# A change to a kernel

A Trainium2 kernel in raw Bass. Each change is traced through the code before it is run; then its result is given, and at the end why.

## The inputs

From the reference program:

~~~python
D_MODEL = 1024
BATCH = 1
SEQ = 512
DEPTH = 2
N_META = 16
MIX_WIDTH = D_MODEL
POOL_WIDTH = MIX_WIDTH // 2
POOL_GROUPS = 4
POOL_GROUP_DIM = POOL_WIDTH // POOL_GROUPS
POOL_WINDOWS = (2, 4, 8, 16)
GLA_WIDTH = MIX_WIDTH - POOL_WIDTH
GLA_HEADS = 4
GLA_KEY_WIDTH = GLA_WIDTH // 2
GLA_DK = GLA_KEY_WIDTH // GLA_HEADS
GLA_DV = GLA_WIDTH // GLA_HEADS
GLA_GATE_RANK = 16
GLA_GATE_TEMP = 16.0
GLA_CHUNK = 64
GLA_PAD = GLA_CHUNK - N_META
D_FF = 2816
IN_PROJ_COLS = POOL_WIDTH + 2 * GLA_KEY_WIDTH + 2 * GLA_WIDTH + GLA_GATE_RANK
DEEPNORM_ALPHA = (2.0 * DEPTH) ** 0.25
DEEPNORM_BETA = (8.0 * DEPTH) ** -0.25
LN_EPS = 1e-5
RMS_EPS = 1e-6
kernel_name = "hymba_pool_gla_macaron_deepnorm"
_drawn_inputs = setup_inputs
def setup_inputs(seed: int = 0) -> dict:
    key = jax.random.key(seed)
    ks = jax.random.split(key, 24)
    f32 = jnp.float32
    def nrm(k, shape, scale):
        return jax.random.normal(k, shape, f32) * scale
    L = DEPTH
    return {
        "x": nrm(ks[0], (BATCH, SEQ, D_MODEL), 1.0),
        "meta_tokens": nrm(ks[1], (N_META, D_MODEL), 1.0),
        "ffn1_w_gate": nrm(ks[2], (L, D_MODEL, D_FF), D_MODEL ** -0.5),
        "ffn1_w_up": nrm(ks[3], (L, D_MODEL, D_FF), D_MODEL ** -0.5),
        "ffn1_w_down": nrm(ks[4], (L, D_FF, D_MODEL), DEEPNORM_BETA * D_FF ** -0.5),
        "ln1_g": 1.0 + nrm(ks[5], (L, D_MODEL), 0.02),
        "ln1_b": nrm(ks[6], (L, D_MODEL), 0.02),
        "w_in": nrm(ks[7], (L, D_MODEL, IN_PROJ_COLS), D_MODEL ** -0.5),
        "w_gate_up": nrm(ks[8], (L, GLA_GATE_RANK, GLA_KEY_WIDTH), GLA_GATE_RANK ** -0.5),
        "b_gate": nrm(ks[9], (L, GLA_KEY_WIDTH), 0.1),
        "w_pool": nrm(ks[10], (L, POOL_GROUPS, POOL_GROUP_DIM, POOL_GROUP_DIM), POOL_GROUP_DIM ** -0.5),
        "pool_scale": 1.0 + nrm(ks[11], (L, POOL_WIDTH), 0.1),
        "gla_norm_g": 1.0 + nrm(ks[12], (L, GLA_WIDTH), 0.02),
        "w_out": nrm(ks[13], (L, MIX_WIDTH, D_MODEL), DEEPNORM_BETA * MIX_WIDTH ** -0.5),
        "ln2_g": 1.0 + nrm(ks[14], (L, D_MODEL), 0.02),
        "ln2_b": nrm(ks[15], (L, D_MODEL), 0.02),
        "ffn2_w_gate": nrm(ks[16], (L, D_MODEL, D_FF), D_MODEL ** -0.5),
        "ffn2_w_up": nrm(ks[17], (L, D_MODEL, D_FF), D_MODEL ** -0.5),
        "ffn2_w_down": nrm(ks[18], (L, D_FF, D_MODEL), DEEPNORM_BETA * D_FF ** -0.5),
        "ln3_g": 1.0 + nrm(ks[19], (L, D_MODEL), 0.02),
        "ln3_b": nrm(ks[20], (L, D_MODEL), 0.02),
    }
def setup_inputs(seed=0):
    import zlib
    import numpy as np
    out = dict(_drawn_inputs(seed))
    spreads = {}
    factors = {'b_gate': 6.077, 'gla_norm_g': 8.0}
    for name, (base, spread) in spreads.items():
        noise = np.random.default_rng([zlib.crc32(name.encode()), seed]).standard_normal(out[name].shape)
        drawn = base * np.exp(spread * noise) if base else spread * noise
        out[name] = __import__('jax').numpy.asarray(drawn.astype(out[name].dtype))
    for name, factor in factors.items():
        out[name] = (out[name] * factor).astype(out[name].dtype)
    return out
~~~

## The kernel

This version passes the check below. Parts that the changes do not touch are left out, as marked.

~~~python
from contextlib import ExitStack
import concourse.bass as bass
from concourse import mybir
F32 = mybir.dt.float32
F32R = mybir.dt.float32r
I32 = mybir.dt.int32
ALU = mybir.AluOpType
ACT = mybir.ActivationFunctionType
P = 128
D = 1024
SEQ = 512
DEPTH = 2
META = 16
T = SEQ + META
HALF = T // 2
KC = D // P
FF = 2816
MT = FF // P
PHASES = ((0, 8), (8, 8), (16, 6))
POOL_W = 512
GROUPS = 4
KEY_W = 256
HEADS = 4
DK = 64
DV = 128
RANK = 16
GATE_TEMP = 16.0
WINDOWS = (2, 4, 8, 16)
ALPHA = (2.0 * DEPTH) ** 0.25
LN_EPS = 1e-5
RMS_EPS = 1e-6
SLOTS = 4
RAWS = 2
TILES = 8
PIECE = TILES * P
CH = 128
NCH = SEQ // CH
TAIL = NCH * CH
LEVELS = (64, 32, 16, 8, 4, 2, 1)
FFN_PIECES = 2 * MT + len(PHASES) * KC
MIX_IN = 16
MIX_OUT = 8
LAYER_PIECES = 2 * FFN_PIECES + MIX_IN + MIX_OUT
IN_TILES = (4, 5, 6, 7, 8, 9, 10, 11, 0, 1, 2, 3, 12, 13, 14, 15)
C_LN = 0
C_BG = 48
C_PS = 50
C_GN = 54
C_WP = 64
C_GU = C_WP + GROUPS * P
C_GL = C_GU + KEY_W
C_ALL = C_GL + KC * RANK
STREAM = 36
DVE_MIX = 0
GROUPS_ORDER = ([("q", 0), ("q", 1), ("k", 0), ("k", 1)] + [("v", h) for h in range(4)]
# ... lines 56 to 58 left out
def gate_piece(l, f, m):
    phase = max(p for p, (m0, _) in enumerate(PHASES) if m0 <= m)
    return l * LAYER_PIECES + (f * (FFN_PIECES + MIX_IN + MIX_OUT) + 2 * m + KC * phase + 1)
def down_piece(l, f, p, mo):
    return l * LAYER_PIECES + (f * (FFN_PIECES + MIX_IN + MIX_OUT) + 2 * sum(PHASES[p]) + KC * p + mo + 1)
def stream_ready(l, idx):
    kind, n = GROUPS_ORDER[idx]
    if kind == "w":
        return "pw_acc", l * 4 + (n + 1)
    if kind in "pg":
        done = 4 * (kind == "g") + n // 2
        if n % 2 == 0:
            return "out_acc", l * 8 + (done + 1)
        return "piece_done", l * LAYER_PIECES + (FFN_PIECES + MIX_IN + done + 1)
    base = {"q": 0, "k": 2, "v": 4, "u": 8, "r": 12}[kind]
    return "piece_done", l * LAYER_PIECES + (FFN_PIECES + base + n + 1)
def build(nc, x_t, stream, params, out_t):
    ctx = ExitStack()
    with ctx:
        def sb(name, shape, dt=F32, where=ctx):
            return where.enter_context(nc.sbuf_tensor(name, shape, dt))
        def sem(name):
            return ctx.enter_context(nc.semaphore(name))
        raw = sb("raw", [P, RAWS, PIECE])
        w_hi = sb("w_hi", [P, SLOTS, PIECE], F32R)
        w_lo = sb("w_lo", [P, SLOTS, PIECE], F32R)
        X = sb("X", [P, KC, T])
        x_hi = sb("x_hi", [P, KC, T], F32R)
        x_lo = sb("x_lo", [P, KC, T], F32R)
        par = sb("par", [P, C_ALL])
        ones_mean = sb("ones_mean", [P, P])
        ones_rms = sb("ones_rms", [P, P])
        ident = sb("ident", [P, P])
        ident_mask = sb("ident_mask", [P, P], I32)
        level_mask = sb("level_mask", [P, len(LEVELS), CH // 2], I32)
        chunk_mask = sb("chunk_mask", [P, T])
        inv_count = sb("inv_count", [P, META])
        warm = sb("warm", [P, 2])
        rms_eps = sb("rms_eps", [P, 1])
        acc_a = sb("acc_a", [P, HEADS, NCH, CH])
        acc_t = sb("acc_t", [META, HEADS, META])
        with ExitStack() as s1:
            sum_x = sb("sum_x", [P, T], F32, s1)
            sum_sq = sb("sum_sq", [P, T], F32, s1)
            sq = sb("sq", [P, 2, T], F32, s1)
            mean_sq = sb("mean_sq", [P, T], F32, s1)
            var = sb("var", [P, T], F32, s1)
            rstd = sb("rstd", [P, T], F32, s1)
            mean = sb("mean", [P, T], F32, s1)
            xhat = sb("xhat", [P, 2, T], F32, s1)
        with ExitStack() as s2:
            ex = sb("ex", [P, 4, T], F32, s2)
            kt = sb("kt", [P, 2, 2, T], F32, s2)
            qt = sb("qt", [P, 2, 2, HALF], F32, s2)
# ... lines 113 to 133 left out
        PS = [ctx.enter_context(nc.psum_tensor(f"PS{i}", [P, 2, 512], F32)) for i in range(4)]
        def pair(i):
            return PS[i][:, :, 0:HALF]
        def halves(ap):
            return ap.rearrange("p (a b) -> p a b", a=2)
        names = """par_loaded consts consts_dve masks raw_hi split_done piece_done out_stored setup row_sync
            silu_done prod_done h_hi_done h_lo_done down_evac
            resid_done sq_done s1_done s2_done mean_acc msq_acc mean_sq_done var_done std_done rstd_done mean_done
            centered xhat_done x_hi_done x_full_done x_lo_done warm_done
            pw_acc out_acc qkv_evac u_evac w_evac sr_evac wop_evac glr_acc glr_done z_acc zb_done abs_done en_done
            ln_done b_step b_done arg_step arg_done exp_done qe_done kdec_done ktqt_step ktqt_done lev_acc lev_evac
            diag_acc diag_evac tdiag_acc tdiag_evac vtr_acc v_tok_done v_tail_done ktr_acc kd_tok_done
            u_acc s_step s_done pool_step pool_done wsplit_step o_acc o_done osq_done ms_acc rms_std o_step o_fin
            o_hi_done o_lo_done acc_zero""".split()
        S = {n: sem(n) for n in names}
# ... lines 149 to 151 left out
        LN_PER = 3
        def wait_stream(eng, l, idx):
            name, value = stream_ready(l, idx)
            eng.wait_ge(S[name], value)
        @block.sync
        def _(sp):
            for n in range(RAWS):
                sp.dma_start(raw[:, n, :], stream[0, n]).then_inc(raw_full[n], 16)
            with sp.Fori(1, (DEPTH * LAYER_PIECES + SLOTS) // RAWS) as i:
                for n in range(RAWS):
                    sp.wait_ge(S["split_done"], i * RAWS + (n - RAWS + 1))
                    sp.dma_start(raw[:, n, :], stream[i, n]).then_inc(raw_full[n], 16)
            for k in range(KC):
                sp.wait_ge(S["x_full_done"], DEPTH * LN_PER * KC - KC + k + 1)
                sp.dma_start(out_t[k * P:(k + 1) * P, :], X[:, k, META:T]).then_inc(S["out_stored"], 16)
            sp.wait_ge(S["out_stored"], 16 * KC)
        @block.gpsimd
        def _(pool):
            def split(slot, done):
                pool.wait_ge(S["raw_hi"], done)
                nc.gpsimd.tensor_tensor(w_lo[:, slot, :], raw[:, slot % RAWS, :], w_hi[:, slot, :].bitcast(F32),
                                        ALU.subtract).then_inc(S["split_done"], 1)
# ... lines 174 to 184 left out
            for i, s in enumerate(LEVELS):
# ... lines 186 to 194 left out
                pool.wait_ge(S["consts"], n)
            nc.gpsimd.memset(acc_t[:, :, :], 0.0).then_inc(S["masks"], 1)
            with pool.Fori(1, DEPTH * LAYER_PIECES // SLOTS + 1) as i:
                for n in range(SLOTS):
                    split(n, i * SLOTS + (n + 1))
        @block.tensor
        def _(pe):
            def tile_products(ps, slot, t, k, rhs_hi, rhs_lo, first, last, half):
                hi = w_hi[:, slot, t * P:(t + 1) * P]
                lo = w_lo[:, slot, t * P:(t + 1) * P]
                tok = slice(half * HALF, (half + 1) * HALF)
                o = PS[ps][:, half, 0:HALF]
                nc.tensor.matmul(o, hi, rhs_hi[:, k, tok], start=first, stop=False)
                nc.tensor.matmul(o, hi, rhs_lo[:, k, tok], start=False, stop=False)
                return nc.tensor.matmul(o, lo, rhs_hi[:, k, tok], start=False, stop=last)
            def chunk_products(LN, k, n):
                pe.wait_ge(S["x_hi_done"], LN * KC + (k + 1))
                hi = [w_hi[:, j, k * P:(k + 1) * P] for j in range(n)]
                lo = [w_lo[:, j, k * P:(k + 1) * P] for j in range(n)]
                for j in range(n):
                    for half in range(2):
                        tok = slice(half * HALF, (half + 1) * HALF)
                        nc.tensor.matmul(PS[j][:, half, 0:HALF], hi[j], x_hi[:, k, tok], start=k == 0, stop=False)
                        nc.tensor.matmul(PS[j][:, half, 0:HALF], lo[j], x_hi[:, k, tok], start=False, stop=False)
                pe.wait_ge(S["x_lo_done"], LN * KC + (k + 1))
                for j in range(n):
                    for half in range(2):
                        tok = slice(half * HALF, (half + 1) * HALF)
                        m = nc.tensor.matmul(PS[j][:, half, 0:HALF], hi[j], x_lo[:, k, tok], start=False,
                                             stop=k == KC - 1)
                    if k == KC - 1:
                        m.then_inc(S["piece_done"], 1)
            def product(ps, slot, rhs_hi, rhs_lo, n, t0=0, k0=0):
                for k in range(n):
                    for half in range(2):
                        m = tile_products(ps, slot, t0 + k, k0 + k, rhs_hi, rhs_lo, k == 0, k == n - 1, half)
                return m
            def ffn(l, f):
                F22, FP, FD = l * 44 + 22 * f, l * LAYER_PIECES + f * (FFN_PIECES + MIX_IN + MIX_OUT), \
                    l * 32 + 16 * f
                LN = l * LN_PER + 2 * f
                piece = 0
                for p, (m0, nm) in enumerate(PHASES):
                    last_phase = p == len(PHASES) - 1
                    prev = 16 * 0
                    def gate_up(i, first, base):
                        for j in range(4):
                            m = i * 2 + (m0 + j // 2)
                            pe.wait_ge(S["split_done"], FP + i * 4 + (base + j + 1))
                            if not first:
                                pe.wait_ge(S["silu_done" if j % 2 == 0 else "prod_done"], F22 + m - 1)
                            elif p > 0:
                                pe.wait_ge(S["down_evac"], FD + (8 * (p - 1) + 4 + j + 1))
                            product(j, j, x_hi, x_lo, KC).then_inc(S["piece_done"], 1)
                    if p == 0:
                        for j in range(3):
                            pe.wait_ge(S["split_done"], FP + (j + 1))
                        for k in range(KC):
                            chunk_products(LN, k, 3)
                        pe.wait_ge(S["split_done"], FP + 4)
                        product(3, 3, x_hi, x_lo, KC).then_inc(S["piece_done"], 1)
                    else:
                        gate_up(0, True, piece)
                    with pe.Fori(1, nm // 2) as i:
                        gate_up(i, False, piece)
                    piece += 2 * nm
                    for mo in range(KC):
                        j = mo % 4
                        pe.wait_ge(S["split_done"], FP + (piece + mo + 1))
                        if mo < 4:
                            pe.wait_ge(S["silu_done" if j % 2 == 0 else "prod_done"],
                                       F22 + (m0 + nm - 1 + mo // 2))
                        elif last_phase:
                            pe.wait_ge(S["resid_done"], LN * KC + (mo - 3))
                        else:
                            pe.wait_ge(S["down_evac"], FD + (8 * p + mo - 3))
                        for k in range(nm):
                            if mo == 0:
                                pe.wait_ge(S["h_lo_done"], F22 + (m0 + k + 1))
                            for half in range(2):
                                m = tile_products(j, (piece + mo) % 4, k, k, h_hi, h_lo, k == 0, k == nm - 1, half)
                        m.then_inc(S["piece_done"], 1)
                    piece += KC
            def ln_stats(LN):
                def sums(ps, parts):
                    for n, part in enumerate(parts):
                        for half in range(2):
                            m = nc.tensor.matmul(PS[ps][:, half, 0:HALF], ones_mean[:, :],
                                                 part[:, half * HALF:(half + 1) * HALF], start=n == 0, stop=n == 1)
                        yield m
                pe.wait_ge(S["s1_done"], LN * 6 + 6)
                mean = sums(0, (sum_x, X[:, KC - 1, :]))
                next(mean)
                pe.wait_ge(S["s2_done"], LN * 6 + 6)
                msq = sums(1, (sum_sq, sq[:, (KC - 1) % 2, :]))
                next(msq)
                pe.wait_ge(S["resid_done"], LN * KC + KC)
                next(mean).then_inc(S["mean_acc"], 1)
                pe.wait_ge(S["sq_done"], LN * KC + KC)
                next(msq).then_inc(S["msq_acc"], 1)
            def group_free(l, idx):
                kind, n = GROUPS_ORDER[idx]
                at = {"q": ("qkv_evac", 8, n), "k": ("qkv_evac", 8, 2 + n), "v": ("qkv_evac", 8, 4 + n),
                      "u": ("u_evac", 4, n), "w": ("w_evac", 4, n), "r": ("sr_evac", 4, n),
                      "p": ("wop_evac", 8, n)}.get(kind)
                if kind == "g":
                    pe.wait_ge(S["resid_done"], l * 24 + (8 + n + 1))
                else:
                    pe.wait_ge(S[at[0]], l * at[1] + (at[2] + 1))
            def mixer(l):
                FP = l * LAYER_PIECES + FFN_PIECES
                LN = l * LN_PER + 1
                for j in range(2):
                    pe.wait_ge(S["split_done"], FP + (j + 1))
                pe.wait_ge(S["par_loaded"], l * 16 + 16)
                for k in range(KC):
                    chunk_products(LN, k, 2)
                    for half in range(2):
                        m = nc.tensor.matmul(PS[2][0:RANK, half, 0:HALF], par[:, C_GL + k * RANK:C_GL + (k + 1) * RANK],
                                             X[:, k, half * HALF:(half + 1) * HALF], start=k == 0, stop=k == KC - 1)
                m.then_inc(S["glr_acc"], 1)
                pieces = [2]
                def project(idx):
                    pe.wait_ge(S["split_done"], FP + (pieces[0] + 1))
                    group_free(l, idx - 2)
                    product(idx % 2, pieces[0] % 4, x_hi, x_lo, KC).then_inc(S["piece_done"], 1)
                    pieces[0] += 1
                def pool_product(idx, g):
                    pe.wait_ge(S["pool_done"], l * 4 + (g + 1))
                    group_free(l, idx - 2)
                    for half in range(2):
                        m = nc.tensor.matmul(PS[idx % 2][:, half, 0:HALF], par[:, C_WP + g * P:C_WP + (g + 1) * P],
                                             ft[:, g % 2, half * HALF:(half + 1) * HALF], start=True, stop=True)
                    m.then_inc(S["pw_acc"], 1)
                def gate_logits():
                    pe.wait_ge(S["glr_done"], l + 1)
                    for t in range(2):
                        for half in range(2):
                            m = nc.tensor.matmul(PS[2 + t][:, half, 0:HALF],
                                                 par[0:RANK, C_GU + t * P:C_GU + (t + 1) * P],
                                                 glr[:, half * HALF:(half + 1) * HALF], start=True, stop=True)
                        m.then_inc(S["z_acc"], 1)
                def rows(h):
                    return slice((h % 2) * DK, (h % 2 + 1) * DK)
                def even_tails(product):
                    product(0)
                    product(2).then_inc(S["row_sync"], 1)
                def odd_tails(product):
                    product(1)
                    return product(3)
                def diagonal():
                    pe.wait_ge(S["qkv_evac"], l * 8 + 4)
                    pe.wait_ge(S["zb_done"], l * 2 + 2)
                    for h in range(HEADS):
                        for c in range(NCH):
                            tok = slice(c * CH, (c + 1) * CH)
                            m = nc.tensor.matmul(PS[2 + h % 2][:, h // 2, tok], qk[rows(h), 2 + h // 2, tok],
                                                 qk[rows(h), h // 2, tok], start=True, stop=True)
                    m.then_inc(S["diag_acc"], 1)
                def tail_diagonal(h):
                    return nc.tensor.matmul(PS[3][0:META, 0, place(h) * META:(place(h) + 1) * META],
                                            qk[rows(h), 2 + h // 2, TAIL:T], qk[rows(h), h // 2, TAIL:T],
                                            start=True, stop=True)
                def v_transpose(h):
                    pe.wait_ge(S["qkv_evac"], l * 8 + (4 + h + 1))
                    if h > 0:
                        pe.wait_ge(S["v_tok_done"], l * 4 + h)
                        pe.wait_ge(S["v_tail_done"], l * 4 + h)
                    for c in range(NCH):
                        nc.tensor.transpose(PS[3][:, 1, c * CH:(c + 1) * CH], ft[:, h % 2, c * CH:(c + 1) * CH], ident[:, :])
                    nc.tensor.transpose(PS[3][0:META, 0, 256:256 + DV], ft[:, h % 2, TAIL:T],
                                        ident[:, :]).then_inc(S["vtr_acc"], 1)
                def k_transpose(t):
                    pe.wait_ge(S["kdec_done"], l + 1)
                    if t == 0:
                        pe.wait_ge(S["v_tok_done"], l * 4 + 4)
                    else:
                        pe.wait_ge(S["kd_tok_done"], l * 2 + 1)
                    for c in range(NCH):
                        m = nc.tensor.transpose(PS[3][:, 1, c * CH:(c + 1) * CH], kdec[:, t, c * CH:(c + 1) * CH], ident[:, :])
                    m.then_inc(S["ktr_acc"], 1)
# ... lines 376 to 385 left out
                    def tail_level(h):
                        return nc.tensor.matmul(PS[3][0:META, 0, place(h) * 8:(place(h) + 1) * 8],
                                                kt[rows(h), i % 2, h // 2, TAIL:T], qt[rows(h), i % 2, h // 2, 256:264],
                                                start=True, stop=True)
# ... lines 390 to 401 left out
                def chunk_updates(t):
                    pe.wait_ge(S["kd_tok_done"], l * 2 + 2)
                    if t == 1:
                        pe.wait_ge(S["s_done"], l * 2 + 1)
                    pe.wait_ge(S["consts_dve"], 1)
                    for h in (2 * t, 2 * t + 1):
                        for c in range(NCH):
                            m = nc.tensor.matmul(PS[3][rows(h), 1, c * DV:(c + 1) * DV], kd_tok[:, t, c, rows(h)],
                                                 v_tok[:, h, c, :], start=True, stop=True)
                    m.then_inc(S["u_acc"], 1)
# ... lines 412 to 428 left out
                def rms(h):
                    pe.wait_ge(S["osq_done"], l * 4 + (h + 1))
                    if h < 2:
                        pe.wait_ge(S["o_done"], l * 4 + (h + 3))
                    else:
                        pe.wait_ge(S["rms_std"], l * 4 + (h - 1))
                    for half in range(2):
                        m = nc.tensor.matmul(PS[2 + h % 2][:, half, 0:HALF], ones_rms[:, :],
                                             ex[:, h, half * HALF:(half + 1) * HALF], start=True, stop=True)
                    m.then_inc(S["ms_acc"], 1)
                def out_product(idx, mo, part, rhs_hi, rhs_lo):
                    piece = MIX_IN + part * 4 + mo // 2
                    if mo % 2 == 0:
                        pe.wait_ge(S["split_done"], FP + (piece + 1))
                    group_free(l, idx - 2)
                    m = product(idx % 2, piece % 4, rhs_hi, rhs_lo, 4, 4 * (mo % 2))
                    m.then_inc(S["out_acc" if mo % 2 == 0 else "piece_done"], 1)
# ... lines 446 to 492 left out
                    if mo in (1, 3):
                        rms(mo - 1)
                        rms(mo)
                pe.wait_ge(S["o_lo_done"], l * 4 + 4)
                for mo in range(8):
                    out_product(28 + mo, mo, 1, x_hi, x_lo)
            pe.wait_ge(S["masks"], 1)
            pe.wait_ge(S["consts_dve"], 1)
            with pe.Fori(0, DEPTH) as l:
                ffn(l, 0)
                ln_stats(l * LN_PER)
                mixer(l)
                ln_stats(l * LN_PER + 1)
                ffn(l, 1)
                ln_stats(l * LN_PER + 2)
        @block.scalar
        def _(act):
            def ffn(l, f):
                F22 = l * 44 + 22 * f
                n = f * (FFN_PIECES + MIX_IN + MIX_OUT)
                for m in range(MT):
                    phase = max(p for p, (m0, _) in enumerate(PHASES) if m0 <= m)
                    act.wait_ge(S["piece_done"], gate_piece(l, f, m))
                    nc.scalar.activation(halves(silu[:, :]), pair(2 * (m % 2)), ACT.Silu).then_inc(S["silu_done"], 1)
                    high(l, n + SLOTS)
                    act.wait_ge(S["prod_done"], F22 + (m + 1))
                    nc.scalar.activation(h_hi[:, m - PHASES[phase][0], :], prod[:, :], ACT.Copy).then_inc(S["h_hi_done"], 1)
                    high(l, n + 1 + SLOTS)
                    n += 2
                    if m == sum(PHASES[phase]) - 1 and m < MT - 1:
                        for mo in range(KC):
                            high(l, n + SLOTS)
                            n += 1
                squares(l, 2 * f, n, 1)
            def high(l, n):
                act.wait_ge(S["piece_done"], l * LAYER_PIECES + (n - SLOTS + 1))
                act.wait_ge(raw_full[n % RAWS], l * (16 * LAYER_PIECES // RAWS) + 16 * (n // RAWS + 1))
                nc.scalar.activation(w_hi[:, n % SLOTS, :], raw[:, n % RAWS, :], ACT.Copy).then_inc(S["raw_hi"], 1)
            def squares(l, r, n, per_piece):
                LN = l * LN_PER + r
                nc.scalar.activation(warm[:, 1:2], warm[:, 0:1], ACT.Sqrt).then_inc(S["warm_done"], 1)
                for k in range(KC):
                    act.wait_ge(S["resid_done"], LN * KC + (k + 1))
                    if k >= 2:
                        act.wait_ge(S["s2_done"], LN * 6 + max(k - 2, 1))
                    nc.scalar.activation(sq[:, k % 2, :], X[:, k, :], ACT.Square).then_inc(S["sq_done"], 1)
                    if (k + 1) % per_piece == 0 and k < KC - 1:
                        high(l, n + SLOTS)
                        n += 1
            def norm(l, r, n):
                LN = l * LN_PER + r
                act.wait_ge(S["var_done"], LN + 1)
                nc.scalar.activation(mean_sq[:, :], var[:, :], ACT.Sqrt).then_inc(S["std_done"], 1)
                high(l, n + SLOTS)
                g = C_LN + 16 * r
                for k in range(KC):
                    act.wait_ge(S["xhat_done"], LN * KC + (k + 1))
                    nc.scalar.activation(x_hi[:, k, :], xhat[:, k % 2, :], ACT.Identity, bias=par[:, g + 8 + k:g + 9 + k],
                                         scale=par[:, g + k:g + k + 1]).then_inc(S["x_hi_done"], 1)
                    nc.scalar.activation(X[:, k, :], xhat[:, k % 2, :], ACT.Identity, bias=par[:, g + 8 + k:g + 9 + k],
                                         scale=par[:, g + k:g + k + 1]).then_inc(S["x_full_done"], 1)
            def mixer(l):
                def evac(idx, out, scale=1.0):
                    wait_stream(act, l, idx)
                    nc.scalar.activation(halves(out), pair(idx % 2), ACT.Copy, scale=scale).then_inc(S["qkv_evac"], 1)
                def exp_of(i):
                    act.wait_ge(S["arg_done"], l * 8 + (i + 2))
                    e = ex[:, 2 * (i % 2):2 * (i % 2) + 2, :] if LEVELS[i] <= META // 2 else \
                        ex[:, 2 * (i % 2):2 * (i % 2) + 2, 0:SEQ]
                    nc.scalar.activation(e, e, ACT.Exp, scale=1.0 / GATE_TEMP).then_inc(S["exp_done"], 1)
                def v_to_tokens(h):
                    act.wait_ge(S["vtr_acc"], l * 4 + (h + 1))
                    nc.scalar.activation(v_tok[:, h, :, :].rearrange("p c d -> p (c d)"), PS[3][:, 1, :],
                                         ACT.Copy).then_inc(S["v_tok_done"], 1)
                def k_to_tokens(t):
                    act.wait_ge(S["ktr_acc"], l * 2 + (t + 1))
                    nc.scalar.activation(kd_tok[:, t, :, :].rearrange("p c d -> p (c d)"), PS[3][:, 1, :],
                                         ACT.Copy).then_inc(S["kd_tok_done"], 1)
# ... lines 571 to 624 left out
                def rms_std(h):
                    act.wait_ge(S["ms_acc"], l * 4 + (h + 1))
                    nc.scalar.activation(halves(ex[:, h, :]), pair(2 + h % 2), ACT.Sqrt,
                                         bias=rms_eps[:, :]).then_inc(S["rms_std"], 1)
                def o_high(h):
                    act.wait_ge(S["o_fin"], l * 4 + (h + 1))
                    nc.scalar.activation(x_hi[:, h, :], qk[:, h, :], ACT.Copy).then_inc(S["o_hi_done"], 1)
# ... lines 632 to 644 left out
            for k in range(KC):
                act.dma_start(X[:, k, :], x_t[k * P:(k + 1) * P, :]).then_inc(x_loaded[k], 16)
            act.dma_start(par[:, :], params[0]).then_inc(S["par_loaded"], 16)
            for n in range(SLOTS):
                act.wait_ge(raw_full[n % RAWS], 16 * (n // RAWS + 1))
                nc.scalar.activation(w_hi[:, n, :], raw[:, n % RAWS, :], ACT.Copy).then_inc(S["raw_hi"], 1)
                for k in ((0, 1, 2), (3, 4), (5, 6), (7,))[n]:
                    act.wait_ge(x_loaded[k], 16)
                    nc.scalar.activation(x_hi[:, k, :], X[:, k, :], ACT.Copy).then_inc(S["x_hi_done"], 1)
            act.wait_ge(S["consts_dve"], 1)
            act.wait_ge(S["par_loaded"], 16)
            with act.Fori(0, DEPTH) as l:
                ffn(l, 0)
                norm(l, 0, FFN_PIECES - 1)
                mixer(l)
                norm(l, 1, FFN_PIECES + MIX_IN + MIX_OUT - 1)
                ffn(l, 1)
                norm(l, 2, LAYER_PIECES - 1)
                act.wait_ge(S["x_full_done"], l * 24 + 24)
                act.dma_start(par[:, :], params[l + 1]).then_inc(S["par_loaded"], 16)
                act.wait_ge(S["par_loaded"], l * 16 + 32)
        @block.vector
        def _(dve):
            V = nc.vector
            def ffn(l, f):
                F22 = l * 44 + 22 * f
                down = 0
                FD = l * 48 + 24 * f
                for p, (m0, nm) in enumerate(PHASES):
                    for m in range(m0, m0 + nm):
                        dve.wait_ge(S["silu_done"], F22 + (m + 1))
                        dve.wait_ge(S["piece_done"], gate_piece(l, f, m) + 1)
                        if m > 0:
                            dve.wait_ge(S["h_lo_done"], F22 + m)
                        V.scalar_tensor_tensor(out=halves(prod[:, :]), in0=pair(2 * (m % 2) + 1), scalar=0.5,
                                               in1=halves(silu[:, :]), op0=ALU.mult, op1=ALU.mult).then_inc(S["prod_done"], 1)
                        dve.wait_ge(S["h_hi_done"], F22 + (m + 1))
                        V.tensor_tensor(h_lo[:, m - m0, :], prod[:, :], h_hi[:, m - m0, :].bitcast(F32),
                                        ALU.subtract).then_inc(S["h_lo_done"], 1)
                    if p == len(PHASES) - 1:
                        resid(l * LN_PER + 2 * f, lambda mo: ("piece_done", down_piece(l, f, p, mo)), 4)
                        break
                    for mo in range(KC):
                        dve.wait_ge(S["piece_done"], down_piece(l, f, p, mo))
                        if p == 0:
                            V.scalar_tensor_tensor(out=halves(X[:, mo, :]), in0=halves(X[:, mo, :]), scalar=ALPHA,
                                                   in1=pair(mo % 4), op0=ALU.mult, op1=ALU.add).then_inc(S["down_evac"], 1)
                        else:
                            dve.wait_ge(S["down_evac"], l * 32 + 16 * f + 8)
                            V.tensor_tensor(halves(X[:, mo, :]), halves(X[:, mo, :]), pair(mo % 4),
                                            ALU.add).then_inc(S["down_evac"], 1)
            def resid(LN, ready, pairs):
                def add_square(k):
                    dve.wait_ge(S["sq_done"], LN * KC + (k + 1))
                    if k == 1:
                        V.tensor_tensor(sum_sq[:, :], sq[:, 0, :], sq[:, 1, :], ALU.add).then_inc(S["s2_done"], 1)
                    elif k > 1:
                        dve.wait_ge(S["s2_done"], LN * 6 + (k - 1))
                        V.tensor_tensor(sum_sq[:, :], sum_sq[:, :], sq[:, k % 2, :], ALU.add).then_inc(S["s2_done"], 1)
                for mo in range(KC):
                    name, value = ready(mo)
                    dve.wait_ge(S[name], value)
                    V.tensor_tensor(halves(X[:, mo, :]), halves(X[:, mo, :]), pair(mo % pairs),
                                    ALU.add).then_inc(S["resid_done"], 1)
                    if mo >= 1:
                        add_square(mo - 1)
                    if 1 <= mo < KC - 1:
                        dve.wait_ge(S["resid_done"], LN * KC + (mo + 1))
                        if mo > 1:
                            dve.wait_ge(S["s1_done"], LN * 6 + (mo - 1))
                        V.tensor_tensor(sum_x[:, :], X[:, 0, :] if mo == 1 else sum_x[:, :], X[:, mo, :],
                                        ALU.add).then_inc(S["s1_done"], 1)
            def norm(LN):
                dve.wait_ge(S["mean_acc"], LN + 1)
                V.tensor_copy(halves(mean[:, :]), pair(0)).then_inc(S["mean_done"], 1)
                dve.wait_ge(S["mean_done"], LN + 1)
                V.tensor_tensor(mean_sq[:, :], mean[:, :], mean[:, :], ALU.mult).then_inc(S["mean_sq_done"], 1)
                dve.wait_ge(S["mean_sq_done"], LN + 1)
                dve.wait_ge(S["msq_acc"], LN + 1)
                V.scalar_tensor_tensor(out=halves(var[:, :]), in0=pair(1), scalar=LN_EPS, in1=halves(mean_sq[:, :]),
                                       op0=ALU.add, op1=ALU.subtract).then_inc(S["var_done"], 1)
                def center(k):
                    V.tensor_tensor(xhat[:, k % 2, :], X[:, k, :], mean[:, :], ALU.subtract).then_inc(S["centered"], 1)
                def lo(k):
                    dve.wait_ge(S["x_full_done"], LN * KC + (k + 1))
                    V.tensor_tensor(x_lo[:, k, :], X[:, k, :], x_hi[:, k, :].bitcast(F32),
                                    ALU.subtract).then_inc(S["x_lo_done"], 1)
                center(0)
                center(1)
                dve.wait_ge(S["std_done"], LN + 1)
                V.reciprocal(rstd[:, :], mean_sq[:, :]).then_inc(S["rstd_done"], 1)
                dve.wait_ge(S["rstd_done"], LN + 1)
                for k in range(KC):
                    dve.wait_ge(S["centered"], LN * KC + (k + 1))
                    V.tensor_tensor(xhat[:, k % 2, :], xhat[:, k % 2, :], rstd[:, :], ALU.mult).then_inc(S["xhat_done"], 1)
                    if k >= 1:
                        lo(k - 1)
                        if k < KC - 1:
                            center(k + 1)
                lo(KC - 1)
            def mixer(l):
                pair_exp = [ex[:, 0:2, :], ex[:, 2:4, :]]
                steps = {"pool": 0, "kq": 0, "arg": 0}
                def step(name, total, ins):
                    steps[name] = steps.get(name, 0) + 1
                    ins.then_inc(S[name], 1)
                    dve.wait_ge(S[name], l * total + steps[name])
                dve.wait_ge(S["glr_acc"], l + 1)
                V.tensor_copy(halves(glr[:, :]), PS[2][0:RANK, :, 0:HALF]).then_inc(S["glr_done"], 1)
                V.memset(acc_a[:, :, :, :], 0.0).then_inc(S["acc_zero"], 1)
                dve.wait_ge(S["zb_done"], l * 2 + 2)
                V.scalar_tensor_tensor(out=ex[:, 0:2, :], in0=bcum[:, :, :], scalar=-1.0, in1=bcum[:, :, :],
                                       op0=ALU.mult, op1=ALU.max).then_inc(S["abs_done"], 1)
                dve.wait_ge(S["ln_done"], l + 1)
                step("b_step", 2, V.scalar_tensor_tensor(out=bcum[:, :, :], in0=bcum[:, :, :], scalar=0.0,
# ... lines 760 to 765 left out
                def chunks(ap, n=CH, upto=SEQ):
                    return ap[:, :, 0:upto].rearrange("p t (c i) -> p t c i", i=n)
# ... lines 768 to 823 left out
                def v_tail_copy(h):
                    dve.wait_ge(S["vtr_acc"], l * 4 + (h + 1))
                    V.tensor_copy(v_tail[:, h, :], PS[3][0:META, 0, 256:256 + DV]).then_inc(S["v_tail_done"], 1)
# ... lines 827 to 846 left out
                def pool_out(g, idx):
                    wait_stream(dve, l, idx)
                    ps_scale = par[:, C_PS + g:C_PS + g + 1]
                    V.tensor_scalar(halves(yp_hi[:, g, :]), pair(idx % 2), ps_scale, None, ALU.mult).then_inc(S["wsplit_step"], 1)
                    V.tensor_scalar(halves(win[:, 0, :]), pair(idx % 2), ps_scale, None, ALU.mult).then_inc(S["wsplit_step"], 1)
                    dve.wait_ge(S["wsplit_step"], l * 8 + (2 * g + 2))
                    V.tensor_tensor(yp_lo[:, g, :], win[:, 0, :], yp_hi[:, g, :].bitcast(F32),
                                    ALU.subtract).then_inc(S["w_evac"], 1)
                    dve.wait_ge(S["masks"], 1)
                    dve.wait_ge(S["w_evac"], l * 4 + (g + 1))
                def states(t):
                    dve.wait_ge(S["u_acc"], l * 2 + (t + 1))
                    step("s_step", 6, V.tensor_copy(state[:, t, 0, :], PS[3][:, 1, 0:DV]))
                    for c in range(1, NCH):
                        x = V.scalar_tensor_tensor(out=state[:, t, c, :], in0=state[:, t, c - 1, :],
                                                   scalar=elast[:, t, c:c + 1], in1=PS[3][:, 1, c * DV:(c + 1) * DV],
                                                   op0=ALU.mult, op1=ALU.add)
                        if c < NCH - 1:
                            step("s_step", 6, x)
                    x.then_inc(S["s_done"], 1)
                def take_o(h):
                    dve.wait_ge(S["o_acc"], l * 4 + (h + 1))
                    V.tensor_copy(qk[:, h, 0:SEQ], PS[2 + h % 2][:, 0, :]).then_inc(S["arg_step"], 1)
                    V.tensor_copy(qk[:, h, TAIL:T], PS[2 + h % 2][:, 1, 0:META]).then_inc(S["o_done"], 1)
                def finish_o(h):
                    dve.wait_ge(S["rms_std"], l * 4 + (h + 1))
                    step("o_step", 8, V.reciprocal(ex[:, h, :], ex[:, h, :]))
                    step("o_step", 8, V.tensor_tensor(qk[:, h, :], qk[:, h, :], ex[:, h, :], ALU.mult))
                    V.scalar_tensor_tensor(out=qk[:, h, :], in0=qk[:, h, :], scalar=par[:, C_GN + h:C_GN + h + 1],
                                           in1=s_r[:, h, :], op0=ALU.mult, op1=ALU.mult).then_inc(S["o_fin"], 1)
                def split_o(h):
                    dve.wait_ge(S["o_hi_done"], l * 4 + (h + 1))
                    V.tensor_tensor(x_lo[:, h, :], qk[:, h, :], x_hi[:, h, :].bitcast(F32),
                                    ALU.subtract).then_inc(S["o_lo_done"], 1)
                def take_pool_part(mo):
                    idx = 20 + mo
                    wait_stream(dve, l, idx)
                    V.scalar_tensor_tensor(out=halves(X[:, mo, :]), in0=halves(X[:, mo, :]), scalar=ALPHA,
                                           in1=pair(idx % 2), op0=ALU.mult, op1=ALU.add).then_inc(S["wop_evac"], 1)
# ... lines 886 to 962 left out
            for c in range(1, NCH + 1):
                V.memset(chunk_mask[:, c * CH:c * CH + 1], 0.0)
            V.memset(chunk_mask[:, 0:1], 0.0).then_inc(S["consts_dve"], 1)
            for k in range(KC):
                dve.wait_ge(S["x_hi_done"], k + 1)
                V.tensor_tensor(x_lo[:, k, :], X[:, k, :], x_hi[:, k, :].bitcast(F32),
                                ALU.subtract).then_inc(S["x_lo_done"], 1)
            dve.wait_ge(S["masks"], 1)
            dve.wait_ge(S["consts_dve"], 1)
            with dve.Fori(0, DEPTH) as l:
                ffn(l, 0)
                norm(l * LN_PER)
                mixer(l)
                norm(l * LN_PER + 1)
                ffn(l, 1)
                norm(l * LN_PER + 2)
def place(h):
    return 2 * (h % 2) + h // 2
def tiles(w):
    k, m = w.shape
    return w.reshape(k // 128, 128, m // 128, 128).transpose(2, 1, 0, 3)
def kernel(x, meta_tokens, ffn1_w_gate, ffn1_w_up, ffn1_w_down, ln1_g, ln1_b, w_in, w_gate_up, b_gate, w_pool,
# ... lines 985 to 988 left out
    A = np.asarray
# ... lines 990 to 1025 left out
    aps = [nc.dram_tensor(name, a.shape, F32, kind="ExternalInput").ap() for name, a in arrays.items()]
    out = nc.dram_tensor("out_t", (D, SEQ), F32, kind="ExternalOutput").ap()
# ... lines 1028 to 1031 left out
~~~

## The check

Each version is built for the chip and then run in the instruction-level simulator with its race detector on. The run must end, and the outputs must be finite and agree with the reference within bounds. A version can fail by a data race, a semaphore race, a deadlock, NaN or inf, wrong values, a read of memory that it has not written, or a refusal by the build. The simulator fills memory that was never written with NaN and refuses most reads of bytes that still belong to an earlier tile. The race detector takes semaphore waits and drains, with what follows from them, as order. Queue order serves between TensorE's matmuls and transposes, except in the row-tile case below; on another engine it does not order a compute instruction's write after an earlier compute instruction's read, whatever the distance. It also counts as data races, when nothing orders them, two engines on one PSUM bank and 32-partition quadrant, reads included; two matmuls from different row tiles of one tiling mode into one bank and quadrant; and two Pool instructions in which different Q7 cores both read or both write the same 16 partitions, the cores being counted from each operand's start partition. A wait on an engine's compute instruction covers its earlier compute instructions. Most reads of SBUF or PSUM bytes last written under another tensor's name are refused, padding included.

## Change 1, to the kernel above

~~~diff
--- before.py
+++ after.py
@@ -37,6 +37,8 @@
 NCH = SEQ // CH
 TAIL = NCH * CH
 LEVELS = (64, 32, 16, 8, 4, 2, 1)
+STAT_N = 6
+STAT = T // STAT_N
 FFN_PIECES = 2 * MT + len(PHASES) * KC
 MIX_IN = 16
 MIX_OUT = 8
@@ -86,7 +88,12 @@
         x_hi = sb("x_hi", [P, KC, T], F32R)
         x_lo = sb("x_lo", [P, KC, T], F32R)
         par = sb("par", [P, C_ALL])
-        ones_mean = sb("ones_mean", [P, P])
+        ones_mean = sb("ones_mean", [P, 1])
+        col_mean = sb("col_mean", [P, STAT_N])
+        col_mean_sq = sb("col_mean_sq", [P, STAT_N])
+        col_var = sb("col_var", [P, STAT_N])
+        col_std = sb("col_std", [P, STAT_N])
+        col_rstd = sb("col_rstd", [P, STAT_N])
         ones_rms = sb("ones_rms", [P, P])
         ident = sb("ident", [P, P])
         ident_mask = sb("ident_mask", [P, P], I32)
@@ -101,9 +108,6 @@
             sum_x = sb("sum_x", [P, T], F32, s1)
             sum_sq = sb("sum_sq", [P, T], F32, s1)
             sq = sb("sq", [P, 2, T], F32, s1)
-            mean_sq = sb("mean_sq", [P, T], F32, s1)
-            var = sb("var", [P, T], F32, s1)
-            rstd = sb("rstd", [P, T], F32, s1)
             mean = sb("mean", [P, T], F32, s1)
             xhat = sb("xhat", [P, 2, T], F32, s1)
         with ExitStack() as s2:
@@ -139,6 +143,7 @@
         names = """par_loaded consts consts_dve masks raw_hi split_done piece_done out_stored setup row_sync
             silu_done prod_done h_hi_done h_lo_done down_evac
             resid_done sq_done s1_done s2_done mean_acc msq_acc mean_sq_done var_done std_done rstd_done mean_done
+            mean_copied mean_spread rstd_spread
             centered xhat_done x_hi_done x_full_done x_lo_done warm_done
             pw_acc out_acc qkv_evac u_evac w_evac sr_evac wop_evac glr_acc glr_done z_acc zb_done abs_done en_done
             ln_done b_step b_done arg_step arg_done exp_done qe_done kdec_done ktqt_step ktqt_done lev_acc lev_evac
@@ -207,11 +212,13 @@
                 nc.tensor.matmul(o, hi, rhs_hi[:, k, tok], start=first, stop=False)
                 nc.tensor.matmul(o, hi, rhs_lo[:, k, tok], start=False, stop=False)
                 return nc.tensor.matmul(o, lo, rhs_hi[:, k, tok], start=False, stop=last)
-            def chunk_products(LN, k, n):
+            def chunk_products(LN, k, n, pieces):
                 pe.wait_ge(S["x_hi_done"], LN * KC + (k + 1))
                 hi = [w_hi[:, j, k * P:(k + 1) * P] for j in range(n)]
                 lo = [w_lo[:, j, k * P:(k + 1) * P] for j in range(n)]
                 for j in range(n):
+                    if k == 0:
+                        pe.wait_ge(S["split_done"], pieces + (j + 1))
                     for half in range(2):
                         tok = slice(half * HALF, (half + 1) * HALF)
                         nc.tensor.matmul(PS[j][:, half, 0:HALF], hi[j], x_hi[:, k, tok], start=k == 0, stop=False)
@@ -236,7 +243,6 @@
                 piece = 0
                 for p, (m0, nm) in enumerate(PHASES):
                     last_phase = p == len(PHASES) - 1
-                    prev = 16 * 0
                     def gate_up(i, first, base):
                         for j in range(4):
                             m = i * 2 + (m0 + j // 2)
@@ -247,10 +253,8 @@
                                 pe.wait_ge(S["down_evac"], FD + (8 * (p - 1) + 4 + j + 1))
                             product(j, j, x_hi, x_lo, KC).then_inc(S["piece_done"], 1)
                     if p == 0:
-                        for j in range(3):
-                            pe.wait_ge(S["split_done"], FP + (j + 1))
                         for k in range(KC):
-                            chunk_products(LN, k, 3)
+                            chunk_products(LN, k, 3, FP)
                         pe.wait_ge(S["split_done"], FP + 4)
                         product(3, 3, x_hi, x_lo, KC).then_inc(S["piece_done"], 1)
                     else:
@@ -276,22 +280,31 @@
                         m.then_inc(S["piece_done"], 1)
                     piece += KC
             def ln_stats(LN):
-                def sums(ps, parts):
-                    for n, part in enumerate(parts):
-                        for half in range(2):
-                            m = nc.tensor.matmul(PS[ps][:, half, 0:HALF], ones_mean[:, :],
-                                                 part[:, half * HALF:(half + 1) * HALF], start=n == 0, stop=n == 1)
-                        yield m
+                def sums(bank, parts):
+                    for c in range(STAT_N):
+                        for n, part in enumerate(parts):
+                            m = nc.tensor.matmul(PS[0][0:STAT, bank, c:c + 1], part[:, c * STAT:(c + 1) * STAT],
+                                                 ones_mean[:, :], start=n == 0, stop=n == len(parts) - 1)
+                    return m
+                def spread(ps, col):
+                    for c in range(STAT_N):
+                        half, at = divmod(c * STAT, HALF)
+                        m = nc.tensor.matmul(PS[ps][:, half, at:at + STAT],
+                                             col[0:STAT, c:c + 1].to_broadcast([STAT, P]),
+                                             ident[0:STAT, 0:STAT], start=True, stop=True)
+                    return m
+                pe.wait_ge(S["masks"], 1)
+                pe.wait_ge(S["consts_dve"], 1)
                 pe.wait_ge(S["s1_done"], LN * 6 + 6)
-                mean = sums(0, (sum_x, X[:, KC - 1, :]))
-                next(mean)
+                pe.wait_ge(S["resid_done"], LN * KC + KC)
+                sums(0, (sum_x, X[:, KC - 1, :])).then_inc(S["mean_acc"], 1)
                 pe.wait_ge(S["s2_done"], LN * 6 + 6)
-                msq = sums(1, (sum_sq, sq[:, (KC - 1) % 2, :]))
-                next(msq)
-                pe.wait_ge(S["resid_done"], LN * KC + KC)
-                next(mean).then_inc(S["mean_acc"], 1)
                 pe.wait_ge(S["sq_done"], LN * KC + KC)
-                next(msq).then_inc(S["msq_acc"], 1)
+                sums(1, (sum_sq, sq[:, (KC - 1) % 2, :])).then_inc(S["msq_acc"], 1)
+                pe.wait_ge(S["mean_done"], LN + 1)
+                spread(1, col_mean).then_inc(S["mean_spread"], 1)
+                pe.wait_ge(S["rstd_done"], LN + 1)
+                spread(3, col_rstd).then_inc(S["rstd_spread"], 1)
             def group_free(l, idx):
                 kind, n = GROUPS_ORDER[idx]
                 at = {"q": ("qkv_evac", 8, n), "k": ("qkv_evac", 8, 2 + n), "v": ("qkv_evac", 8, 4 + n),
@@ -304,11 +317,9 @@
             def mixer(l):
                 FP = l * LAYER_PIECES + FFN_PIECES
                 LN = l * LN_PER + 1
-                for j in range(2):
-                    pe.wait_ge(S["split_done"], FP + (j + 1))
                 pe.wait_ge(S["par_loaded"], l * 16 + 16)
                 for k in range(KC):
-                    chunk_products(LN, k, 2)
+                    chunk_products(LN, k, 2, FP)
                     for half in range(2):
                         m = nc.tensor.matmul(PS[2][0:RANK, half, 0:HALF], par[:, C_GL + k * RANK:C_GL + (k + 1) * RANK],
                                              X[:, k, half * HALF:(half + 1) * HALF], start=k == 0, stop=k == KC - 1)
@@ -496,8 +507,6 @@
                 pe.wait_ge(S["o_lo_done"], l * 4 + 4)
                 for mo in range(8):
                     out_product(28 + mo, mo, 1, x_hi, x_lo)
-            pe.wait_ge(S["masks"], 1)
-            pe.wait_ge(S["consts_dve"], 1)
             with pe.Fori(0, DEPTH) as l:
                 ffn(l, 0)
                 ln_stats(l * LN_PER)
@@ -530,6 +539,7 @@
                 nc.scalar.activation(w_hi[:, n % SLOTS, :], raw[:, n % RAWS, :], ACT.Copy).then_inc(S["raw_hi"], 1)
             def squares(l, r, n, per_piece):
                 LN = l * LN_PER + r
+                act.wait_ge(S["consts_dve"], 1)
                 nc.scalar.activation(warm[:, 1:2], warm[:, 0:1], ACT.Sqrt).then_inc(S["warm_done"], 1)
                 for k in range(KC):
                     act.wait_ge(S["resid_done"], LN * KC + (k + 1))
@@ -541,8 +551,9 @@
                         n += 1
             def norm(l, r, n):
                 LN = l * LN_PER + r
+                act.wait_ge(S["par_loaded"], l * 16 + 16)
                 act.wait_ge(S["var_done"], LN + 1)
-                nc.scalar.activation(mean_sq[:, :], var[:, :], ACT.Sqrt).then_inc(S["std_done"], 1)
+                nc.scalar.activation(col_std[0:STAT, :], col_var[0:STAT, :], ACT.Sqrt).then_inc(S["std_done"], 1)
                 high(l, n + SLOTS)
                 g = C_LN + 16 * r
                 for k in range(KC):
@@ -651,8 +662,6 @@
                 for k in ((0, 1, 2), (3, 4), (5, 6), (7,))[n]:
                     act.wait_ge(x_loaded[k], 16)
                     nc.scalar.activation(x_hi[:, k, :], X[:, k, :], ACT.Copy).then_inc(S["x_hi_done"], 1)
-            act.wait_ge(S["consts_dve"], 1)
-            act.wait_ge(S["par_loaded"], 16)
             with act.Fori(0, DEPTH) as l:
                 ffn(l, 0)
                 norm(l, 0, FFN_PIECES - 1)
@@ -716,27 +725,36 @@
                                         ALU.add).then_inc(S["s1_done"], 1)
             def norm(LN):
                 dve.wait_ge(S["mean_acc"], LN + 1)
-                V.tensor_copy(halves(mean[:, :]), pair(0)).then_inc(S["mean_done"], 1)
+                V.tensor_copy(col_mean[0:STAT, :], PS[0][0:STAT, 0, 0:STAT_N]).then_inc(S["mean_done"], 1)
                 dve.wait_ge(S["mean_done"], LN + 1)
-                V.tensor_tensor(mean_sq[:, :], mean[:, :], mean[:, :], ALU.mult).then_inc(S["mean_sq_done"], 1)
+                V.tensor_tensor(col_mean_sq[0:STAT, :], col_mean[0:STAT, :], col_mean[0:STAT, :],
+                                ALU.mult).then_inc(S["mean_sq_done"], 1)
                 dve.wait_ge(S["mean_sq_done"], LN + 1)
                 dve.wait_ge(S["msq_acc"], LN + 1)
-                V.scalar_tensor_tensor(out=halves(var[:, :]), in0=pair(1), scalar=LN_EPS, in1=halves(mean_sq[:, :]),
-                                       op0=ALU.add, op1=ALU.subtract).then_inc(S["var_done"], 1)
-                def center(k):
-                    V.tensor_tensor(xhat[:, k % 2, :], X[:, k, :], mean[:, :], ALU.subtract).then_inc(S["centered"], 1)
+                V.scalar_tensor_tensor(out=col_var[0:STAT, :], in0=PS[0][0:STAT, 1, 0:STAT_N], scalar=LN_EPS,
+                                       in1=col_mean_sq[0:STAT, :], op0=ALU.add, op1=ALU.subtract).then_inc(S["var_done"], 1)
+                def center(k, mu=mean):
+                    if mu is mean:
+                        V.tensor_tensor(xhat[:, k % 2, :], X[:, k, :], mean[:, :], ALU.subtract).then_inc(S["centered"], 1)
+                    else:
+                        V.tensor_tensor(halves(xhat[:, k % 2, :]), halves(X[:, k, :]), mu,
+                                        ALU.subtract).then_inc(S["centered"], 1)
                 def lo(k):
                     dve.wait_ge(S["x_full_done"], LN * KC + (k + 1))
                     V.tensor_tensor(x_lo[:, k, :], X[:, k, :], x_hi[:, k, :].bitcast(F32),
                                     ALU.subtract).then_inc(S["x_lo_done"], 1)
-                center(0)
+                dve.wait_ge(S["std_done"], LN + 1)
+                V.reciprocal(col_rstd[0:STAT, :], col_std[0:STAT, :]).then_inc(S["rstd_done"], 1)
+                dve.wait_ge(S["mean_spread"], LN + 1)
+                center(0, pair(1))
+                V.tensor_copy(halves(mean[:, :]), pair(1)).then_inc(S["mean_copied"], 1)
+                dve.wait_ge(S["mean_copied"], LN + 1)
                 center(1)
-                dve.wait_ge(S["std_done"], LN + 1)
-                V.reciprocal(rstd[:, :], mean_sq[:, :]).then_inc(S["rstd_done"], 1)
-                dve.wait_ge(S["rstd_done"], LN + 1)
+                dve.wait_ge(S["rstd_spread"], LN + 1)
                 for k in range(KC):
                     dve.wait_ge(S["centered"], LN * KC + (k + 1))
-                    V.tensor_tensor(xhat[:, k % 2, :], xhat[:, k % 2, :], rstd[:, :], ALU.mult).then_inc(S["xhat_done"], 1)
+                    V.tensor_tensor(halves(xhat[:, k % 2, :]), halves(xhat[:, k % 2, :]), pair(3),
+                                    ALU.mult).then_inc(S["xhat_done"], 1)
                     if k >= 1:
                         lo(k - 1)
                         if k < KC - 1:
@@ -967,7 +985,6 @@
                 dve.wait_ge(S["x_hi_done"], k + 1)
                 V.tensor_tensor(x_lo[:, k, :], X[:, k, :], x_hi[:, k, :].bitcast(F32),
                                 ALU.subtract).then_inc(S["x_lo_done"], 1)
-            dve.wait_ge(S["masks"], 1)
             dve.wait_ge(S["consts_dve"], 1)
             with dve.Fori(0, DEPTH) as l:
                 ffn(l, 0)
~~~

### Trace

1. Hunks in order.
   - Constants: STAT_N=6, STAT=528/6=88.
   - `ones_mean` becomes [P,1]. Five `col_*` tensors [P,6] are added.
   - `mean_sq`, `var` and `rstd` leave s1.
   - New semaphores: `mean_copied`, `mean_spread`, `rstd_spread`.
   - `chunk_products` takes the `split_done` waits inside, at k==0. `ffn` and `mixer` drop theirs, and the dead name `prev` goes.
   - `ln_stats` sums into PS[0] banks 0 and 1, then spreads into PS[1] and PS[3].
   - PE's start waits on `masks` and `consts_dve` move into `ln_stats`.
   - ACT's `consts_dve` wait moves to `squares`, and its `par_loaded` wait moves to `norm`. The sqrt now runs on `col_var`.
   - DVE `norm` is rewritten. DVE's start wait on `masks` is removed.

2. Shapes of `sums`. The stationary operand is `part[:, c*88:(c+1)*88]` with K=128, M=88, and the moving operand is `ones_mean` with N=1. The output is `PS[0][0:88, bank, c:c+1]`. c=0 takes tokens 0..87, c=3 takes 264..351, and c=5 takes 440..527, so the last slice ends at T. All operands are F32 in SBUF with F32 PSUM output, which is legal.

3. Does the start flag of c=1 destroy c=0? The Trainium skill's PSUM page says the first matmul's flag clears written-bits over the bank and quadrants, not data. Each c runs start then stop before the next c begins, so no group is open when the bits are cleared. The sums survive.

4. `spread`: `divmod(c*88, 264)` gives (0,0), (0,88), (0,176), (1,0), (1,88), (1,176). Both halves are filled to 264. With lhsT[k,m]=col[k,c] and rhs=ident[k,n], the output at [m,n] is col[n,c] on all 128 partitions, which is token c*88+n. K=88 and M=128 start at partition 0, as `sums` does, so no second row tile arises. The stationary operand has a zero free step, while dim 0 still steps partitions. The Trainium skill states no rule against that free step.

5. PSUM free for `sums`? After `ffn`, resid reads pair(mo%4), the last read being PS[3] at mo=7. PE now waits `resid_done` LN*8+8 before any stat write. That covers PS[0], PS[1] and PS[3]. After `mixer`, PS[3] was also read for rms. PE waited `o_lo_done` l*4+4, which follows `o_hi_done`, `o_fin` and `rms_std`, so those reads have ended too.

6. Bank conflicts inside the norm.
   - DVE copies PS[0] bank 0 after `mean_acc` while PE may write PS[0] bank 1. These are two banks of a [2,512] F32 tensor.
   - DVE reads PS[0] bank 1 after `msq_acc` while PE writes PS[1].
   - DVE reads PS[1] after `mean_spread` while PE writes PS[3].
   No pair meets in one bank.

7. PSUM reuse by the next phase. For LN=0, `chunk_products(1, 0, 2)` first waits `x_hi_done` 9. ACT gives that after `xhat_done` 1, which follows DVE's `mean_copied` wait, so PS[0] and PS[1] reads are over. PS[3] is read by DVE through k=7. In `mixer` its next write is gate_logits, after `glr_done`, which DVE issues after lo(7), and lo(7) waits `x_full_done` 8. After LN=2 the next write is `product(3, 3, ...)`, past `x_lo_done` 32. After LN=1 the same place waits `x_lo_done` 24. Each covers the last multiply.

8. Split waits. At k=0, j=0, 1, 2 wait FP+1, FP+2, FP+3, each ahead of that j's first matmul. Building the AP lists earlier reads nothing. The x_lo loop comes after all of them. Mixer gives FP+1 and FP+2. Slot 3 keeps its own wait.

9. Can the new handshakes cycle? PE posts `mean_acc`, then `msq_acc` (needing `s2_done` +6 and `sq_done` +8, both from resid and squares), and only then waits `mean_done`. DVE posts `mean_done`, `mean_sq_done` and `var_done`. ACT posts `std_done`. DVE posts `rstd_done`, then waits `mean_spread`, whose PE side needs only `mean_done`. PE then posts `rstd_spread`. ACT's `high` calls need `piece_done` values PE reached before `ln_stats`. There is no cycle at LN=0, and the +1 counts repeat through LN=5.

10. Write-after-read on the small tensors.
    - `col_mean`: PE's read is covered by `mean_spread`, DVE's by `mean_sq_done`.
    - `col_mean_sq`: its read is covered through `var_done` and ACT's `std_done`.
    - `col_var`: ACT's read is covered by `std_done`.
    - `col_std`: DVE's reciprocal precedes `xhat_done`, which ACT waits on before its next sqrt.
    - `col_rstd`: PE's read is covered by `rstd_spread`.
    Rows 88..127 are never read.

11. `mean` and `xhat`. center(0) and the copy only read PS[1]. The copy is followed by a wait before center(1) reads `mean`. The multiply for k waits `centered` LN*8+k+1. center(2) overwrites xhat slot 0 after `x_full_done` +1. The next LN's `mean` write follows all centered waits. Each DVE instruction has at most one PSUM input.

12. Aliasing. s1 shrinks, so `mean` moves from 7T to 4T and `xhat` from 8T to 5T, while `sum_x`, `sum_sq` and `sq` stay put. The remaining scopes are partly left out. Is `mean` or `xhat` now over live bytes? Both are first written after `mean_acc`, hence after all phase products and resid. ACT's and DVE's next-phase scratch writes follow either PE results that need `x_lo_done` +8 or lo(7). Whatever shares the bytes has finished. s1 loses three rows and the outer growth is 120 bytes against 508 removed, so space closes.

13. Removed start waits. Before the first LN, the FFN touches no mask or constant tensor. The warm sqrt has its `consts_dve` wait ahead of it. `par` is first read by ACT in `norm`, after `par_loaded` l*16+16 (16, then 32). DVE lost `masks`, yet its mixer reads follow `mean_acc`, and PE waited `masks` before producing that, so the order follows transitively. PE's use of `ident` and `ones_mean` follows both waits. The setup lines that fill them are left out.

14. Arithmetic: the column mean is (sum_x + X7)/D, given the constant's unchanged value. Variance is E[x²]+eps−mean², std is its square root and rstd the reciprocal, which is spread per token. This is the former formula.

15. Weighing: no fault was found. The riskiest new access is DVE reading PS[3] through k=7 beside PE's next phase, which is closed by `x_lo_done` +8 and by `glr_done`. Some doubt remains over the zero-step stationary operand and the unprinted setup. A pass is forecast.

Verdict before the run: it passes the check (chance of passing: 84 in 100).

### Result

The version passed the check.

## Why change 1 passed

A near version failed with a data race:

~~~text
PsumBankConflict: PSUM bank conflict (core 0): DVE READ(PS0) and the earlier PE WRITE(PS0) both use PSUM bank 0, partitions 0-31, and nothing orders them: the earlier instruction is PE instruction #3190 and engine DVE is only synchronized with PE instructions through #3180.
Prior Instruction I-2817 :  PE Matmult out=[dt.float32@PS0_set+10:[[1024, 88], [1, 1]]] in=[dt.float32@ones_mean_set:[[1, 128], [1, 1]], dt.float32@sq_set+880:[[1056, 128], [1, 88]]] start_tensor_calc=False stop_tensor_calc=True tile_size=(128, 128) tile_position=(0, 0) 
[cut]
~~~

From that version to this one:

~~~diff
--- before.py
+++ after.py
@@ -281,8 +281,8 @@
                     piece += KC
             def ln_stats(LN):
-                def sums(at, parts):
+                def sums(bank, parts):
                     for c in range(STAT_N):
                         for n, part in enumerate(parts):
-                            m = nc.tensor.matmul(PS[0][0:STAT, 0, at + c:at + c + 1], part[:, c * STAT:(c + 1) * STAT],
+                            m = nc.tensor.matmul(PS[0][0:STAT, bank, c:c + 1], part[:, c * STAT:(c + 1) * STAT],
                                                  ones_mean[:, :], start=n == 0, stop=n == len(parts) - 1)
                     return m
@@ -301,5 +301,5 @@
                 pe.wait_ge(S["s2_done"], LN * 6 + 6)
                 pe.wait_ge(S["sq_done"], LN * KC + KC)
-                sums(STAT_N, (sum_sq, sq[:, (KC - 1) % 2, :])).then_inc(S["msq_acc"], 1)
+                sums(1, (sum_sq, sq[:, (KC - 1) % 2, :])).then_inc(S["msq_acc"], 1)
                 pe.wait_ge(S["mean_done"], LN + 1)
                 spread(1, col_mean).then_inc(S["mean_spread"], 1)
@@ -732,5 +732,5 @@
                 dve.wait_ge(S["mean_sq_done"], LN + 1)
                 dve.wait_ge(S["msq_acc"], LN + 1)
-                V.scalar_tensor_tensor(out=col_var[0:STAT, :], in0=PS[0][0:STAT, 0, STAT_N:2 * STAT_N], scalar=LN_EPS,
+                V.scalar_tensor_tensor(out=col_var[0:STAT, :], in0=PS[0][0:STAT, 1, 0:STAT_N], scalar=LN_EPS,
                                        in1=col_mean_sq[0:STAT, :], op0=ALU.add, op1=ALU.subtract).then_inc(S["var_done"], 1)
                 def center(k, mu=mean):
~~~

The easiest place to break is the overlap that `ln_stats` leaves open. PE posts `mean_acc` and goes on to the square sums, waiting only for `s2_done` and `sq_done`. DVE meanwhile runs `V.tensor_copy(col_mean[0:STAT, :], PS[0][0:STAT, 0, 0:STAT_N])` on the strength of `mean_acc` alone. Nothing orders that read with the second set of sums. `sums(1, ...)` writing `PS[0][0:STAT, bank, c:c + 1]` keeps it right: half 1 of a `[P, 2, 512]` F32 tensor is the next 2 KiB bank.

The near version wrote columns 6 to 11 of half 0. Its message shows `PS0_set+10`, which is at=6, c=4, with `sq_set+880` = 528 + 4*88. Each `sums` call issues 12 matmuls. If #3180 is the last mean matmul, c=4, n=1 is the tenth after it, #3190, as printed. The DVE read is likely the `col_mean` copy, since DVE is synchronised only through #3180; the message does not print it.

The rule comes from the check's text, the message and the Trainium skill's PSUM page: two engines may not share a bank and 32-partition quadrant unordered, disjoint columns included. The page measures a TensorE write with a VectorE read there as `PSUM_COLLISION` on trn2. This kernel on a chip: not run.

The trace in hindsight. Step 6 decided it: it pairs DVE's copy of bank 0 after `mean_acc` with PE's write of bank 1, exactly the pair the near version broke. Steps 5 and 7 close the PSUM hand-over before and after the norm.

Recounted and right: 88, 120 and 508 bytes, 4T and 5T, `x_hi_done` 9, `x_lo_done` 24 and 32.

Step 15 ranks PS[3] as the riskiest access, although the near run points to PS[0]. Step 12 rests partly on unprinted allocations and scratch writes, and step 7 on unprinted mixer order. Steps 13 and 14 rest on unprinted setup. The pass settles these, and the zero-step stationary operand, for the build and simulator only.

To carry over. When statistics that had separate PSUM tensors are packed into one, check by bank and quadrant, not by column, that no engine reads the first result while PE writes the second without a wait between them.
